# A change to a kernel

A Trainium2 kernel in raw Bass. Each change is traced through the code before it is run; then its result is given, and at the end why.

## The inputs

From the reference program:

~~~python
D_MODEL = 1024
BATCH = 1
SEQ = 256
DEPTH = 2
HEAD_DIM = 64
N_MIX_HEADS = D_MODEL // HEAD_DIM
CONV_WIDTH = D_MODEL // 4
CONV_GROUPS = CONV_WIDTH // HEAD_DIM
RET_HEADS = (N_MIX_HEADS - CONV_GROUPS) // 2
MOBA_HEADS = N_MIX_HEADS - CONV_GROUPS - RET_HEADS
RET_WIDTH = RET_HEADS * HEAD_DIM
MOBA_WIDTH = MOBA_HEADS * HEAD_DIM
IN_COLS = 4 * RET_WIDTH + 3 * MOBA_WIDTH + 3 * CONV_WIDTH
CONV_K = 3
RET_CHUNK = 128
MOBA_BLOCK = 256
MOBA_TOPK = 3
MOBA_Q_CHUNK = 16
REL_BUCKETS = 32
REL_MAX_DIST = 128
ROPE_BASE = 10000.0
D_FF = 256 * ((8 * D_MODEL // 3 + 255) // 256)
DN_ALPHA = (2.0 * DEPTH) ** 0.25
DN_BETA = (8.0 * DEPTH) ** -0.25
LN_EPS = 1e-5
F32 = jnp.float32
CTX_LEN = 256
GRID_W = 64
N_Q_HEADS = 8
N_KV_HEADS = 2
GQA_GROUP = N_Q_HEADS // N_KV_HEADS
Q_WIDTH = N_Q_HEADS * HEAD_DIM
KV_WIDTH = N_KV_HEADS * HEAD_DIM
CONV_WIDTH_2 = D_MODEL - Q_WIDTH
CONV_KERNEL = 31
IN_COLS_2 = Q_WIDTH + 2 * KV_WIDTH + 2 * CONV_WIDTH_2
Q_BLOCK = 128
def setup_inputs(seed=0):
    out = dict(first_inputs(seed))
    for name, value in second_inputs(seed + 1).items():
        if name != "x":
            out[name + "_2"] = value
    return out
def setup_inputs(seed=0):
    import zlib
    import numpy as np
    out = dict(_drawn_inputs(seed))
    spreads = {}
    factors = {'rel_bias': 3.522,
     'q_gain_2': 8.0,
     'k_gain_2': 8.0,
     'conv_b_2': 3.861,
     'ln_g_2': 4.602,
     'ln_b_2': 5.14,
     'beta_attn_2': 5.265,
     'beta_conv_2': 5.383,
     'final_g_2': 2.825}
    for name, (base, spread) in spreads.items():
        noise = np.random.default_rng([zlib.crc32(name.encode()), seed]).standard_normal(out[name].shape)
        drawn = base * np.exp(spread * noise) if base else spread * noise
        out[name] = __import__('jax').numpy.asarray(drawn.astype(out[name].dtype))
    for name, factor in factors.items():
        out[name] = (out[name] * factor).astype(out[name].dtype)
    return out
~~~

## The kernel

This version passes the check below. Parts that the changes do not touch are left out, as marked.

~~~python
from collections import namedtuple
from contextlib import ExitStack
import concourse.bass as bass
import numpy as np
from concourse import mybir
F32 = mybir.dt.float32
I32 = mybir.dt.int32
U32 = mybir.dt.uint32
ALU = mybir.AluOpType
ACT = mybir.ActivationFunctionType
AX = mybir.AxisListType.X
P = 128
D = 1024
S = 256
TT = S // P
DK = D // P
L = 2
# ... lines 18 to 34 left out
EH, EK, TOPK = 8, 128, 16
PICKS = EH * TOPK
WORDS = 6
N_EXP = EK * EK
LOW = -3.0e38
RING = 8
BESIDE = RING + TT
(SLOT_ROWS, SLOT_G, SLOT_PROJ, SLOT_KV, SLOT_W0B, SLOT_W1B, SLOT_W0A, SLOT_W1A,
 SLOT_W2A, SLOT_W2B, SLOT_W3A, SLOT_W3B) = range(12)
SLOT_FROM_TO = [(0, 72), (0, 76), (0, 76), (0, 76), (0, 256), (0, 256), (24, 256), (24, 256), (76, 256), (76, 256), (76, 256), (76, 256)]
SLOTS_OF_CHUNK = [(SLOT_W0A, SLOT_W0B), (SLOT_W1A,), (SLOT_W2A, SLOT_W2B), (SLOT_W3A, SLOT_W3B)]
PLACES = 8
Fetch = namedtuple("Fetch", ["slot", "place", "turn", "follows", "first"])
def ring_plan(n_rows):
    last, of_row, turns, in_place = [-1] * len(SLOT_FROM_TO), [], [0] * PLACES, [-1] * PLACES
    for n in range(n_rows):
        slot = min((i for i, (a, b) in enumerate(SLOT_FROM_TO) if a <= n < b), key=lambda i: (last[i], i))
        place = slot % PLACES
        of_row.append(Fetch(slot, place, turns[place], in_place[place], last[slot] < 0))
        last[slot] = in_place[place] = n
        turns[place] += 1
    return of_row, turns, last
ROW_AT, TURNS_TAKEN, LAST_USE = ring_plan(256)
NSCALE = 4
TAP_HEADS = 12
def taps_at(i):
# ... lines 61 to 66 stand in the diff
WCOL = 4096
MODS_N, MODP, MODW = 6, 4, D // 4
MOD_SETUP, MOD_BESIDE = 2, 6
# ... lines 70 to 72 left out
PAIRED = sum((a1 - a0) * nb for a0, a1, nb in PAIRED_ROWS)
# ... lines 74 to 77 left out
PER_LAYER = ("inputs_loaded rows_loaded late_rows_loaded stored groups_done dve_step silu_ready gates_loaded stat_ready "
             "root_ready norm_ready xT_ready cols_ready proj_ready conv_in_ready rot_ready qkT_ready max_ready probs_ready "
# ... lines 80 to 86 left out
        self.n, self.at = 0, {}
    def mark(self, *name):
        self.n += 1
        self.at[name] = self.n
# ... lines 91 to 93 left out
class Banks:
    def __init__(self, pe, banks):
        self.pe, self.banks, self.i, self.read_out = pe, banks, 0, {}
    def take(self, sem, value):
        b = self.banks[self.i % len(self.banks)]
        self.i += 1
        self.hold(b, sem, value)
# ... lines 101 to 108 left out
    def hold(self, b, sem, value):
        if b in self.read_out:
            self.pe.wait_ge(*self.read_out[b])
        self.read_out[b] = (sem, value)
# ... lines 113 to 126 left out
def program(nc, A, out):
    with ExitStack() as ctx:
        named = {}
        def sem(name):
            return ctx.enter_context(nc.semaphore(name))
        def sbuf(name, shape, dt=F32, at=None):
            named[name] = named.get(name, 0) + 1
            name += f"_{named[name]}" if named[name] > 1 else ""
            return (at or ctx).enter_context(nc.sbuf_tensor(name, shape, dt))
        mod_stored = [sem(f"mod_stored{i}") for i in range(2)]
        row_landed = [sem(f"row_landed{i}") for i in range(BESIDE)]
        pair_landed = [sem(f"pair_landed{i}") for i in range(PLACES)]
        first_loaded = [sem(f"first_loaded{i}") for i in range(WS)]
# ... lines 140 to 146 stand in the diff
        mod_loaded = [sem(f"mod_loaded{i}") for i in range(3)]
        mod_bias_loaded = sem("mod_bias_loaded")
        keys_loaded = sem("keys_loaded")
        up_loaded = [sem(f"up_loaded{i}") for i in range(UPS)]
        down_loaded = [sem(f"down_loaded{i}") for i in range(2)]
        left_used = sem("left_used")
# ... lines 153 to 159 stand in the diff
            return Signals(weights_loaded=[sem(f"weights_loaded{i}_{which}") for i in range(WS)],
                           **{name: sem(f"{name}_{which}") for name in PER_LAYER})
        layers = [layer_signals(l) for l in range(L)]
# ... lines 163 to 178 left out
        X = sbuf("X", [P, TT, D])
# ... lines 180 to 182 left out
        ROWS = sbuf("ROWS", [P, RING, D])
        H = sbuf("H", [P, TT, D])
        ACC = sbuf("ACC", [P, TT, D])
        PROD = sbuf("PROD", [P, D])
# ... lines 187 to 193 left out
        XF = X[:].rearrange("p t d -> p (t d)")
        MODB = XF[0:1, 0:D]
        MODS = XF[:, D:D + 2 * MODW].rearrange("p (i n) -> p i n", i=2)
        COEF = sbuf("COEF", [P, TT, PICKS])
        BASE = sbuf("BASE", [P, 1])
        IDXV = [COEF[:, 1, :].bitcast(I32), sbuf("IDXV", [P, PICKS], I32)[:]]
        KV = sbuf("KV", [P, 2 * D])
# ... lines 201 to 204 left out
        x_dram = A["x"].rearrange("o (t p) d -> p (o t) d", p=P)
        ctx_dram = A["ctx_2"].rearrange("o (t p) d -> p (o t) d", p=P)
        out_dram = out.rearrange("o (t p) d -> p (o t) d", p=P)
        one_by_one = A["peer_uv_2"].rearrange("l n (c d) -> (l n c) d", c=2)
        in_pairs = A["peer_uv_2"].rearrange("l n e -> (l n) e")
        def wview(name, l, o, n):
            return A[name][:, D * o:D * (o + n)].rearrange("l (p k n) -> l p k n", p=P, k=DK)[l]
# ... lines 212 to 215 left out
            def link(ins):
                ins.then_inc(s.dve_step, 1)
                dve.wait_ge(s.dve_step, count.next())
# ... lines 219 to 253 left out
        def small_rows(sp, l):
            sp.dma_start(COLR[0:TAPS2, :], A["conv_w_2"][l]).then_inc(small_loaded, 16)
            for i, name in enumerate(("conv_b_2", "beta_attn_2", "beta_conv_2")):
                sp.dma_start(COLR[TAPS2 + i:TAPS2 + i + 1, :], A[name].rearrange("(o l) n -> l o n", o=1)[l]).then_inc(small_loaded, 16)
            for i, name in enumerate(("q_gain_2", "k_gain_2")):
                sp.dma_start(GAIN[:, i, :], A[name].rearrange("(o l) n -> l o n", o=1)[l].to_broadcast([P, HD])).then_inc(gains_loaded, 16)
            for i, name in enumerate(("ln_g_2", "ln_b_2")):
                sp.dma_start(LNR[:, i, :], A[name].rearrange("(o l) n -> l o n", o=1)[l].to_broadcast([P, CW2])).then_inc(gains_loaded, 16)
        def raw_load(sp, l):
            sp.dma_start(RAW[0:3 * FT, :], A["ffn_conv_w"].rearrange("l k (f p) -> l (k f) p", p=P)[l]).then_inc(raw_loaded, 16)
            sp.dma_start(RAW[3 * FT:3 * FT + 6, :], A["conv_w"].rearrange("l k (f p) -> l (k f) p", p=P)[l]).then_inc(raw_loaded, 16)
        def pair_slot(n):
            slot = ROW_AT[n].slot
            if slot < SLOT_W0B:
                return B["EARLY"][slot]
            i, half = {SLOT_W0B: (0, 1), SLOT_W1B: (1, 1), SLOT_W0A: (0, 0), SLOT_W1A: (1, 0),
                       SLOT_W2A: (2, 0), SLOT_W2B: (2, 1), SLOT_W3A: (3, 0), SLOT_W3B: (3, 1)}[slot]
# ... lines 271 to 278 left out
        def beside_slot(l, n):
            i = (l * 2 * PICKS + n) % BESIDE
            return ROWS[:, i, :] if i < RING else ACC[:, i - RING, :]
# ... lines 282 to 298 stand in the diff
        def mod_piece(g, j):
            if MOD_HOME[g] in PIECES:
                return PIECES[MOD_HOME[g]][j].rearrange("p (k n) -> p k n", k=DK)
# ... lines 302 to 310 left out
        def mod_src(g):
            l, i = divmod(g, MODS_N)
            n = P * D * D // P
            return A["w_mod_2"][l, i * n:(i + 1) * n].rearrange("(p j k n) -> p j k n", p=P, j=MODP, k=DK)
# ... lines 315 to 322 left out
        def mod_bias(sp, g):
            l, i = divmod(g, MODS_N)
            sp.dma_start(mod_bias_row(g), A["b_mod_2"][l:l + 1, i * D:(i + 1) * D]).then_inc(mod_bias_loaded, 16)
        def mod_pe(pe, s, banks, groups, g):
            pe.wait_ge(mod_landed(g), 16 * sum(MODP if MOD_HOME[i] in PIECES else 1 for i in range(g + 1) if mod_landed(i) is mod_landed(g)))
# ... lines 328 to 358 left out
        def stream_buffers(ph, latent):
            B = {}
            B["KTC"] = KV[:, 0:L * KVH * S].rearrange("p (l h s) -> p l h s", l=L, h=KVH)
            B["VC"] = KV[:, L * KVH * S:KV_WORDS].rearrange("p (l t n) -> p l t n", l=L, t=TT)
            B["QR"] = sbuf("QR", [P, TT, QW + 2 * KVW], at=ph)
            B["T1"] = PROD[:, 0:TT * 320].rearrange("p (t n) -> p t n", t=TT)
            B["QKT"] = sbuf("QKT", [P, 2 * D], at=ph)
            B["QT"] = B["QKT"][:, 0:D].rearrange("p (k s) -> p k s", k=QH // 2)
            B["KT"] = B["QKT"][:, D:2 * D].rearrange("p (h s) -> p h s", h=KVH)
            B["V"] = sbuf("V", [P, 2 * TT, KVW], at=ph)
            if latent:
                B["SCALE"] = sbuf("SCALE", [P, NSCALE, P], at=ph)
            B["SUM"] = sbuf("SUM", [P, 2, TT * QH], at=ph)
            B["NMAX"] = sbuf("NMAX", [P, TT * QH], at=ph)
            B["BN"] = sbuf("BN", [P, TT, 8], at=ph)
            B["TV"] = sbuf("TV", [P, 2 * EH, TOPK], at=ph)
            B["PROJ2"] = sbuf("PROJ2", [P, 2 * D if latent else TT * QKV2], at=ph)
            B["PROJ"] = B["PROJ2"][:, 0:TT * QKV2].rearrange("p (t n) -> p t n", t=TT)
            B["COLC"] = sbuf("COLC", [P, CW2 // P, TAPS2 + 3], at=ph)
            B["MODC"] = sbuf("MODC", [P, 16], at=ph)
            B["ROW"] = [ACC[:, 0, :], ACC[:, 1, :], sbuf("ROW", [P, D], at=ph)[:]]
            AR = ROWS[:].rearrange("p k d -> p (k d)")
# ... lines 381 to 391 left out
            B["KEYS"] = B["PROJ2"][:, 0:1024]
            if latent:
                B["EARLY"] = [AR[:, 2 * D:4 * D], G[:, 0:2 * D], B["PROJ2"][:, 0:2 * D], KV[:, 0:2 * D]]
            B["TI"] = sbuf("TI", [P, 2 * EH, TOPK], U32, at=ph)
            B["TF"] = sbuf("TF", [P, 2 * EH, TOPK], at=ph)
# ... lines 397 to 428 left out
        def stream_pe_in(pe, s, banks, groups, B, beside=None, first=0, turned=0):
# ... lines 430 to 451 left out
            pe.wait_ge(s.rot_ready, 1)
# ... lines 453 to 540 left out
        def peer_pe(pe, s, banks, groups, B, heads, first=0):
# ... lines 542 to 581 left out
        def latent_mixer_pe(pe, s, banks, groups, B, first):
# ... lines 583 to 631 left out
            def product(name, t, c, sem, value):
# ... lines 633 to 636 left out
                b = banks.take(sem, value)
# ... lines 638 to 708 left out
        def stream_sp(sp, s, groups, B, l, who, beside=None, first=0, left=False, before=None):
# ... lines 710 to 715 left out
            def gates():
                for i in range(3):
                    sp.dma_start(B["ROW"][i], m[:, (2 + i) * D:(3 + i) * D].to_broadcast([P, D])).then_inc(s.gates_loaded, 16)
# ... lines 719 to 723 left out
            else:
                before()
                gates()
                if left:
                    sp.wait_ge(left_used, LEFT)
                    sp.dma_start(cs_dram[L - 1], H[:, 0, :]).then_inc(s.stored, 16)
                for c in range(4, 8):
                    last = {4: ("proj", 0, 1), 5: ("proj", 1, 1), 6: ("u", 3), 7: ("u", 7)}[c]
                    sp.wait_ge(s.groups_done, groups.of(*last))
                    late_chunk(c)
            sp.wait_ge(s.rot_ready, 1)
            for c in range(2):
                sp.dma_start(B["KEYS"].rearrange("p (h c d) -> p h c d", h=EH, c=2)[:, :, c, :],
                             A["peer_keys_2"][l][:, c].rearrange("h k d -> k h d")).then_inc(s.late_rows_loaded, 16)
# ... lines 738 to 757 left out
        def stream_act_in(act, s, groups, B, nk, beside=None, left=False, turned=0, rooted=0):
# ... lines 759 to 765 left out
            for j in range(8):
# ... lines 767 to 769 left out
                if left and j == 0:
                    act.wait_ge(left_used, 2)
# ... lines 772 to 864 left out
        def latent_mixer_act(act, s, groups, B, left):
# ... lines 866 to 911 left out
            if left:
# ... lines 913 to 923 left out
            for b in (2, 3):
                act.wait_ge(*groups.at["left", b])
# ... lines 926 to 959 left out
        def stream_pool(pool, s, groups, B, left=False):
            if left:
                for i in range(LEFT):
# ... lines 963 to 969 stand in the diff
            for k in range(TAPS2):
# ... lines 971 to 976 stand in the diff
                ins.then_inc(s.stat_ready, 1)
                cur["stat"] += 1
# ... lines 979 to 1010 left out
            stream_dve_norm(dve, s, norms, B, SRC, t)
        def left_sums(dve, i0, i1):
# ... lines 1013 to 1019 stand in the diff
            statistic, inverse, inverse_root, sum_squares = norms
            for t in range(TT):
                if t >= turned:
                    stream_dve_head(dve, s, norms, groups, B, SRC, t)
            if left:
                left_sums(dve, LEFT_SECOND, LEFT)
# ... lines 1026 to 1034 left out
            link(nc.vector.tensor_tensor(q, q, r[:, 0:TT * 10].rearrange("p (t h o) -> p t h o", t=TT, o=1).to_broadcast([P, TT, 10, HD]), ALU.mult))
            for i, (a, b) in enumerate(((0, 8), (8, 10))):
                gain = GAIN[:, i:i + 1, :].rearrange("p (t h) d -> p t h d", t=1)
                ins = nc.vector.tensor_tensor(q[:, :, a:b, :], q[:, :, a:b, :], gain.to_broadcast([P, TT, b - a, HD]), ALU.mult)
            link(ins)
            kdst = B["QR"][:, :, QW:].rearrange("p t (h c d) -> p t h c d", h=KVH, c=2)
            if latent:
                cos, sin = angles(C_COS2), angles(C_SIN2)
                for a, b in ((0, 8), (8, 10)):
# ... lines 1044 to 1048 left out
                    cb, sb_ = cos.to_broadcast([P, TT, n, 32]), sin.to_broadcast([P, TT, n, 32])
# ... lines 1050 to 1066 left out
            if latent:
                for h in range(KVH):
                    nc.vector.tensor_copy(B["KT"][:, h, 0:S], B["KTC"][:].rearrange("p l h s -> p (l h) s")[:, bass.ds(l * KVH + h, 1), :].rearrange("p o s -> p (o s)"))
                link(nc.vector.tensor_copy(B["V"][:, 0:TT, :], B["VC"][:].rearrange("p l t n -> p l (t n)")[:, bass.ds(l, 1), :].rearrange("p o n -> p (o n)").rearrange("p (t n) -> p t n", t=TT)))
            dve.sem_inc(s.rot_ready, 1)
# ... lines 1072 to 1088 left out
        def context_mixer_dve(dve, s, link, norms, groups, B, SRC):
# ... lines 1090 to 1092 left out
            def conv_norm(step):
# ... lines 1094 to 1104 left out
                else:
                    dve.wait_ge(s.conv_read, TT)
                    link(nc.vector.tensor_tensor(B["Y"], B["Y"], LNR[:, 0:1, :].to_broadcast([P, TT, CW2]), ALU.mult))
                    nc.vector.tensor_tensor(B["Y"], B["Y"], LNR[:, 1:2, :].to_broadcast([P, TT, CW2]), ALU.add).then_inc(s.act_in_ready, 1)
# ... lines 1109 to 1239 left out
        def search_for(dve, s, link, B, heads, latent, silus):
# ... lines 1241 to 1265 left out
            def packed(n, h0, h1, picks):
                tf, jf, ei, shift = B["TF"][:, 2 * h0:2 * h1, :], B["JF"][:, :, picks], B["EI"][:, 0:2, picks], B["J"][:, :, picks]
                word = B["TI"][:, 2 * h0:2 * h1, 0:WORDS].bitcast(F32)
                last = TOPK - 2 * WORDS
# ... lines 1270 to 1355 left out
        with ExitStack() as ph:
# ... lines 1357 to 1359 left out
            AR = ROWS[:].rearrange("p k d -> p (k d)")
# ... lines 1361 to 1409 left out
            def setup_sp(sp):
                s = layers[0]
                sp.dma_start(SCR[0:8, :], A["c_2"].rearrange("o (k p) -> (o k) p", p=P)).then_inc(s.inputs_loaded, 16)
                sp.dma_start(SCR[8:16, :], A["c_ctx_2"].rearrange("(k p) -> k p", p=P)).then_inc(s.inputs_loaded, 16)
                sp.dma_start(C[:], A["consts"]).then_inc(consts_loaded, 16)
                for g in range(MOD_SETUP):
                    mod_bias(sp, g)
                sp.dma_start(CX[:], ctx_dram).then_inc(ctx_loaded, 16)
# ... lines 1418 to 1425 left out
            def setup_act(act):
                s, groups = layers[0], of_setup
                act.dma_start(REL[0:REL_BUCKETS, :], A["rel_bias"]).then_inc(s.rows_loaded, 16)
                act.dma_start(BUCK, A["buckets"]).then_inc(s.rows_loaded, 16)
# ... lines 1430 to 1474 left out
            def context_pe(pe):
# ... lines 1476 to 1481 left out
                def beside(banks, i):
                    mod_pe(pe, s, banks, groups, MOD_SETUP + i)
                stream_pe_in(pe, s, banks, groups, BC, beside, first=1, turned=TT)
                context_mixer_pe(pe, s, banks, groups, BC, beside)
# ... lines 1486 to 1489 left out
            def context_sp(sp):
                s, groups = layers[1], of_context
                setup_sp(sp)
                def beside(late_chunk, gates):
# ... lines 1494 to 1509 left out
                stream_sp(sp, s, groups, BC, 0, 1, beside, first=1)
# ... lines 1511 to 1521 left out
                mod_bias(sp, 6)
                mod_load(sp, 7)
# ... lines 1524 to 1530 stand in the diff
                sp.wait_ge(s.groups_done, groups.of("mod", 6))
                mod_bias(sp, 7)
# ... lines 1533 to 1551 left out
            def context_act(act):
                s, groups = layers[1], of_context
                def beside(i):
                    mod_act(act, s, groups, MOD_SETUP + i)
                setup_act(act)
                stream_act_in(act, s, groups, BC, S, beside, rooted=TT)
                act.wait_ge(consts_loaded, 16)
                context_mixer_act(act, s, groups, BC, beside)
# ... lines 1560 to 1566 left out
            def context_dve(dve):
# ... lines 1568 to 1570 left out
                dve.wait_ge(ctx_loaded, 16)
# ... lines 1572 to 1593 left out
        with ExitStack() as ph:
            PROJ = sbuf("PROJ1", [P, TT, QKV1], at=ph)
            DEC = sbuf("DEC", [P, RET_H, 3 * P], at=ph)
            BIAS = G[:].rearrange("p (h n) -> p h n", h=MOBA_H)
            PP = sbuf("PP", [P, 4 * 3 * P], at=ph)
            CF = sbuf("CF", [P, 6 * S], at=ph)
            COLS = sbuf("COLS", [P, 3 * FT + 6], at=ph)
            ALPHAI = sbuf("ALPHAI", [P, P], at=ph)
            NM = sbuf("NM1", [P, 2 * MOBA_H], at=ph)
            SUM = sbuf("SUM1", [P, 2, 2 * MOBA_H], at=ph)
            BN = sbuf("BN1", [P, TT, 14], at=ph)
# ... lines 1605 to 1622 left out
            def ups_before(l, slot):
                return l * len(range(slot, PAIRS, UPS))
# ... lines 1625 to 1629 left out
            PROJ_CH = [(o, min(512, QKV1 - o)) for o in range(0, QKV1, 512)]
            CONV_CH = [(QKV1, 512), (QKV1 + 512, 256)]
            IN_CH = PROJ_CH + CONV_CH
# ... lines 1633 to 1639 stand in the diff
            of_first = [Groups() for _ in range(L)]
            def first_pe(pe):
                for l in range(L):
                    s, groups = layers[l], of_first[l]
                    banks = Banks(pe, [0, 1, 2, 3])
                    if l == 0:
# ... lines 1646 to 1652 stand in the diff
                    b = banks.take(s.cols_ready, 1)
                    nc.tensor.transpose(PS[:, b, 0:3 * FT + 6], RAW[:], ident[0:3 * FT + 6, 0:3 * FT + 6]).then_inc(
                        s.groups_done, groups.mark("cols"))
                    for i, (c, t) in enumerate(PROJ_ORDER):
                        n = PROJ_CH[c][1]
                        if i in TURNS:
# ... lines 1659 to 1661 left out
                            for j in range(2):
                                b = banks.take(s.xT_ready, u * 2 + j + 1)
                                for k in range(4):
                                    o = (4 * j + k) * P
                                    ins = nc.tensor.transpose(PS[:, b, k * P:(k + 1) * P], X[:, u, o:o + P], ident)
# ... lines 1667 to 1688 left out
                    pe.wait_ge(s.rot_ready, 1)
# ... lines 1690 to 1752 left out
                    for t in range(TT):
# ... lines 1754 to 1761 left out
                        if t == 1:
                            pe.wait_ge(beside_used, 2 * PICKS * l + EARLY + TURNED + (RET_H + MOBA_H) * PER_HEAD + LATE)
# ... lines 1764 to 1795 left out
            def first_sp(sp):
                for l in range(L):
# ... lines 1798 to 1808 left out
                    last = [("proj", c, 1) for c in range(NPC)]
                    if l == 0:
                        sp.dma_start(DEC[:].rearrange("p h n -> p (h n)"), A["decay"]).then_inc(tables_loaded, 16)
                        sp.dma_start(G[:], bias_dram).then_inc(tables_loaded, 16)
                    for c in range(4, 10):
                        sp.wait_ge(s.groups_done, groups.of(*last[c - 4]))
# ... lines 1815 to 1856 left out
                    if l == 0:
                        sp.wait_ge(beside_used, 2 * PICKS)
                        sp.dma_start(cs_dram[l], PROD[:]).then_inc(s.stored, 16)
            def first_act(act):
# ... lines 1861 to 1872 left out
                for l in range(L):
# ... lines 1874 to 1892 left out
                    act.wait_ge(s.rot_ready, 1)
# ... lines 1894 to 1925 left out
                    for i in range(PAIRS):
                        if i == len(DOTS) - 1:
                            act.wait_ge(beside_used, 2 * PICKS * l + PICKS)
# ... lines 1929 to 1937 left out
            def first_dve(dve):
# ... lines 1939 to 1941 left out
                for l in range(L):
# ... lines 1943 to 1948 left out
                    taken = {"dots": 0, "sums": 0}
                    def dots(n, h):
                        for m in range(taken["dots"], taken["dots"] + n):
                            beside_in(dve, l, m)
                            nc.vector.tensor_tensor_reduce(beside_slot(l, m), beside_slot(l, m), h, 1.0, 0.0, ALU.mult, ALU.add,
                                                           DOT[:, 0, m:m + 1]).then_inc(beside_used, 1)
                        taken["dots"] += n
                    def sums(n):
                        for m in range(taken["sums"], taken["sums"] + n):
                            slot, coef, total = beside_slot(l, PICKS + m), COEF[:, 0, m:m + 1], H[:, 0, :] if l else PROD[:]
                            beside_in(dve, l, PICKS + m)
                            if m == 0:
                                nc.vector.tensor_scalar(total, slot, coef, None, ALU.mult).then_inc(beside_used, 1)
                            else:
                                dve.wait_ge(beside_used, 2 * PICKS * l + PICKS + m)
                                nc.vector.scalar_tensor_tensor(total, slot, coef, total, ALU.mult, ALU.add).then_inc(beside_used, 1)
                        taken["sums"] += n
# ... lines 1966 to 1978 left out
                    ins.then_inc(s.rot_ready, 1)
                    dots(TURNED, in_psum)
                    dve.wait_ge(s.conv_in_ready, 6)
                    dve.wait_ge(s.rot_ready, 1)
# ... lines 1983 to 1993 left out
                    if l == 0:
                        dve.wait_ge(tables_loaded, 32)
# ... lines 1996 to 2005 left out
                    def spread(ap):
                        return ap.rearrange("p (t h o) -> p t h o", t=TT, o=1).to_broadcast([P, TT, RET_H, HD])
# ... lines 2008 to 2046 left out
                    def norm(t, halves, i, rows):
# ... lines 2048 to 2053 left out
                        for n in range(2):
                            ins = nc.vector.tensor_scalar(X[:, t, n * 512:(n + 1) * 512], halves(n), BN[:, t, 12:13],
# ... lines 2056 to 2058 left out
                        link(nc.vector.tensor_tensor(X[:, t, :], X[:, t, :], PROJ[:, 0, rows:rows + D], ALU.mult))
                        nc.vector.tensor_tensor(X[:, t, :], X[:, t, :], PROJ[:, 1, rows:rows + D], ALU.add).then_inc(s.h_ready, 1)
                    dve.wait_ge(s.late_rows_loaded, 32)
                    for t in range(TT):
                        for c in range(2):
                            dve.wait_ge(s.groups_done, groups.of("mix", c, t))
                            cols = slice(c * 512, (c + 1) * 512)
                            nc.vector.scalar_tensor_tensor(X[:, t, cols], X[:, t, cols], ALPHA, PS[:, groups.at["mix", c, t, "bank"], :],
                                                           ALU.mult, ALU.add).then_inc(s.mix_read, 1)
                        dve.wait_ge(s.mix_read, 2 * t + 2)
                        norm(t, lambda n: X[:, t, n * 512:(n + 1) * 512], 1 + t, 0)
                    dve.wait_ge(s.catT_ready, 4)
                    nc.vector.memset(APAD[:, :, :, 0:2], 0.0).then_inc(s.conv_done, 1)
                    def rows_beside(i):
                        if i < len(DOTS):
                            dots(DOTS[i], H[:, l, :])
                        else:
                            if i == len(DOTS):
                                dve.wait_ge(s.gelu_ready, 1)
                                link(nc.vector.tensor_tensor(COEF[:, 0, :], DOT[:, 0, :], WGT[:, l, :], ALU.mult))
                            sums(SUMS[l][i - len(DOTS)])
# ... lines 2080 to 2101 left out
                    for i in range(PAIRS):
                        hidden(i, i % 2)
                    sums(BEHIND)
# ... lines 2105 to 2111 stand in the diff
                        norm(t, lambda n: PS[:, 4 + 2 * t + n, :], 3 + t, D)
                        if t == 0 and l + 1 < L:
                            dve.wait_ge(cleared, 2)
                            columns(l + 1)
                        if l + 1 == L:
# ... lines 2117 to 2123 stand in the diff
                            pool.wait_ge(layers[1].groups_done, of_context.of("mod", L * MODS_N - 1))
                            clear_layer(pool, 0)
                        if l == 0 and n in (0, 2):
                            pool.wait_ge(layers[1].picks_ready, 1 + n // 2)
                        if l == 0 and n == RING:
# ... lines 2129 to 2134 left out
                        if l * 2 * PICKS + n >= BESIDE:
                            pool.wait_ge(beside_used, l * 2 * PICKS + n - BESIDE + 1)
                        index = IDX[:, l, :] if n < PICKS else IDXV[l]
                        nc.gpsimd.indirect_dma_start(
                            beside_slot(l, n), None, one_by_one, bass.IndirectOffsetOnAxis(index[:, n % PICKS:n % PICKS + 1], 0),
                        ).then_inc(row_landed[(l * 2 * PICKS + n) % BESIDE], 16)
        AR = ROWS[:].rearrange("p k d -> p (k d)")
        KX = AR[:, 0:2 * D].rearrange("p (t d) -> p t d", t=TT)
        KS = AR[:, 2 * D:4 * D].rearrange("p (t d) -> p t d", t=TT)
# ... lines 2144 to 2152 left out
        def keys_pe_rows(pe, s, banks, groups):
            pe.wait_ge(s.norm_ready, 2 * TT)
            transposes(pe, s, banks, groups, "kxT", lambda t, k: KS[:, t, k * P:(k + 1) * P], DK, s.xT_ready, 8)
# ... lines 2156 to 2162 left out
        def keys_pe_turn(pe, s, banks, groups):
            pe.wait_ge(s.rot_ready, 2)
            transposes(pe, s, banks, groups, "kT", lambda t, k: KD[:, t, k].rearrange("p c d -> p (c d)"), KVH, s.qkT_ready, 3)
        def keys_sp(sp, s, B):
            sp.wait_ge(s.picks_ready, TT * EH)
            sp.wait_ge(s.stored, 16)
            for dst, src in ((KX, cx_dram.rearrange("p (t d) -> p t d", t=TT)), (KS, cs_dram.rearrange("t p d -> p t d")),
                             (KGATE, mod_dram[0, 1:2, 5 * D:6 * D].to_broadcast([P, D])),
                             (GAIN[:, 1, :], A["k_gain_2"][1:2, :].to_broadcast([P, HD])),
# ... lines 2172 to 2187 left out
            act.wait_ge(s.groups_done, groups.of("kT", 0))
            nc.scalar.copy(B["KTC"][:, 1], PS[:, groups.at["kT", 0, "bank"], :].rearrange("p (k s) -> p k s", k=KVH)).then_inc(s.qkT_ready, 1)
        def keys_dve(dve, s, link, groups, B, statistic, inverse, step):
# ... lines 2191 to 2196 stand in the diff
                    ins = nc.vector.tensor_tensor_reduce(PROD[:], KX[:, t, :], KX[:, t, :], 1.0, 0.0, ALU.mult, ALU.add, st[:, 0, t:t + 1])
                    if t == 0:
                        link(ins)
                statistic(ins)
            elif step == 1:
                r = inverse(8, TT)
                for t in range(TT):
                    nc.vector.tensor_scalar(KS[:, t, :], KX[:, t, :], r[:, t:t + 1], None, ALU.mult).then_inc(s.norm_ready, 1)
# ... lines 2205 to 2214 left out
            else:
                r = inverse(9, TT * KVH)
                link(nc.vector.tensor_tensor(k4, k4, r[:, 0:4].rearrange("p (t h o) -> p t h o", t=TT, o=1).to_broadcast([P, TT, KVH, HD]), ALU.mult))
                for c in range(2):
                    ins = nc.vector.tensor_tensor(KD[:, :, :, c, :], k4, GAIN[:, 1:2, :].rearrange("p (t o) d -> p t o d", t=1).to_broadcast([P, TT, KVH, HD]), ALU.mult)
                ins.then_inc(s.rot_ready, 1)
# ... lines 2221 to 2228 left out
        def group_of(g):
            return 0 if g < TOPK else 1 if g < 2 * TOPK else g // (2 * TOPK) + 1
# ... lines 2231 to 2237 stand in the diff
                    s, groups = layers[l], of_layer[l]
                    if l == 0:
# ... lines 2240 to 2283 left out
            def latent_sp(sp):
                for l in range(L):
# ... lines 2286 to 2292 stand in the diff
                    stream_sp(sp, s, groups, B, l, 0, first=1, left=l == 0, before=before)
                    sp.wait_ge(s.h_ready, TT)
                    sp.dma_start(B["ROW"][2], mod_dram[l][0:1, 5 * D:6 * D].to_broadcast([P, D])).then_inc(s.rows_loaded, 16)
                    if l == 0:
                        keys_sp(sp, s, B)
                    if l + 1 < L:
                        sp.wait_ge(s.rot_ready, 2)
                        small_load(sp, l + 1, 0)
                        pair_in(sp, l, TT * PICKS - 1)
# ... lines 2302 to 2308 stand in the diff
                sp.wait_ge(out_stored, 16 * TT)
            def latent_act_head(act):
                act.wait_ge(cleared, 3)
                stream_act_head(act, layers[0], of_layer[0], B, 0)
            def latent_act(act):
                for l in range(L):
                    s, groups = layers[l], of_layer[l]
                    stream_act_in(act, s, groups, B, 2 * S, left=l == 0, turned=1)
# ... lines 2317 to 2321 left out
                    for n in range(TT * PICKS):
# ... lines 2323 to 2349 left out
                        nc.scalar.activation(COEF[:, t, one], DOT[:, t, one], ACT.Copy, scale=WGT[:, t, one]).then_inc(s.coef_ready, 1)
# ... lines 2351 to 2353 left out
                        nc.scalar.activation(SCALE[:, n % NSCALE, :], ident, ACT.Copy, scale=COEF[:, t, one]).then_inc(s.scale_ready, 1)
                root(act, layers[L - 1], 1, 9, 1.0 / D, 1)
            links, norms = [], []
            def latent_dve_head(dve, t):
# ... lines 2358 to 2362 left out
                stream_dve_stat(dve, norms[0], X, t)
# ... lines 2364 to 2367 left out
                stream_dve_norm(dve, layers[0], norms[0], B, X, t)
            def latent_dve(dve):
# ... lines 2370 to 2376 stand in the diff
                    statistic, inverse = norms[l][0:2]
                    stream_dve_in(dve, s, link, norms[l], groups, B, X, l, True, 1 + l, left=l == 0, turned=TT - l)
                    within, later = latent_mixer_dve(dve, s, link, norms[l], groups, B, X)
# ... lines 2380 to 2383 left out
                    def onto_stream(t):
                        dve.wait_ge(s.rows_loaded, 16)
                        sums = PS[:, SUMS2[t]:SUMS2[t] + 2, :].rearrange("p n d -> p (n d)")
                        dve.wait_ge(s.scaled_rows_used, (t + 1) * PICKS)
                        link(nc.vector.tensor_tensor(ACC[:, t, :], sums, B["ROW"][2], ALU.mult))
                        nc.vector.tensor_tensor(X[:, t, :], X[:, t, :], ACC[:, t, :], ALU.add).then_inc(s.sums_added, 1)
# ... lines 2390 to 2393 left out
                    for n in range(TT * PICKS):
# ... lines 2395 to 2410 left out
                        if l + 1 == L and n == FINAL_STAT:
                            stream_dve_stat(dve, norms[l], X, 0)
                        if l + 1 == L and n == FINAL_NORM:
                            final(0)
                        if l + 1 < L and n == NEXT_STAT:
                            dve.wait_ge(cleared, 4)
                            stream_dve_stat(dve, norms[l + 1], X, 0)
                        if l + 1 < L and n == NEXT_NORM:
                            stream_dve_norm(dve, layers[l + 1], norms[l + 1], B, X, 0)
# ... lines 2420 to 2424 left out
                stream_dve_stat(dve, norms[L - 1], X, 1)
                final(1)
            def latent_pool(pool):
                for l in range(L):
                    s, groups = layers[l], of_layer[l]
                    stream_pool(pool, s, groups, B, left=l == 0)
                    free = {SLOT_ROWS: [(s.conv_ready, 2)], SLOT_G: [(s.rot_ready, 1), (s.act_in_ready, TT)],
                            SLOT_PROJ: [(s.rot_ready, 1), (s.groups_done, groups.of("keys", 1))], SLOT_KV: [(s.rot_ready, 1)],
# ... lines 2433 to 2436 left out
                    for n in range(TT * PICKS):
# ... lines 2438 to 2445 left out
                        if fetch.first:
                            for which, count in free[fetch.slot]:
                                pool.wait_ge(which, count)
                        nc.gpsimd.indirect_dma_start(
                            pair_slot(n), None, in_pairs, bass.IndirectOffsetOnAxis(IDX[:, t, m:m + 1], 0),
# ... lines 2451 to 2547 left out
~~~

## The check

Each version is built for the chip and then run in the instruction-level simulator with its race detector on. The run must end, and the outputs must be finite and agree with the reference within bounds. A version can fail by a data race, a semaphore race, a deadlock, NaN or inf, wrong values, a read of memory that it has not written, or a refusal by the build. The simulator fills memory that was never written with NaN and refuses most reads of bytes that still belong to an earlier tile.

## Change 1, to the kernel above

~~~diff
--- before.py
+++ after.py
@@ -61,6 +61,11 @@
     return range(TAPS2 * i // TAP_HEADS, TAPS2 * (i + 1) // TAP_HEADS)
 LEFT = 26
 LEFT_FIRST, LEFT_SECOND = 5, 8
+POOLED, POOLED_SLOTS = 10, 3
+BESIDE_ROWS = L * 2 * PICKS - LEFT - POOLED
+def left_slot(i):
+    return i if i < RING else 2 + (i - RING) % (RING - 2)
+ROWS_LANDED = [len(range(i, BESIDE_ROWS, BESIDE)) + sum(left_slot(j) == i for j in range(LEFT)) for i in range(BESIDE)]
 FOUND = [(0, 0, 1), (0, 1, 2)] + [(t, 2 * q, 2 * q + 2) for t in range(TT) for q in range(4) if t + q]
 UPS = 3
 WS = 4
@@ -140,7 +145,6 @@
         raw_loaded = sem("raw_loaded")
         small_loaded = sem("small_loaded")
         gains_loaded = sem("gains_loaded")
-        x_loaded = sem("x_loaded")
         cleared = sem("cleared")
         consts_loaded = sem("consts_loaded")
         mod_read = sem("mod_read")
@@ -153,7 +157,8 @@
         beside_used = sem("beside_used")
         ctx_loaded = sem("ctx_loaded")
         tables_loaded = sem("tables_loaded")
-        final_loaded = sem("final_loaded")
+        pooled = sem("pooled")
+        pool_scaled = sem("pool_scaled")
         final_ready = sem("final_ready")
         out_stored = sem("out_stored")
         def layer_signals(which):
@@ -282,17 +287,42 @@
         def beside_in(engine, l, n):
             n += l * 2 * PICKS
             engine.wait_ge(row_landed[n % BESIDE], 16 * (n // BESIDE + 1))
-        def left_slot(i):
-            return i if i < RING else 2 + (i - RING) % (RING - 2)
         def left_in(engine, i):
             slot = left_slot(i)
-            beside = (L * 2 * PICKS - LEFT - 1 - slot) // BESIDE + 1
+            beside = (BESIDE_ROWS - 1 - slot) // BESIDE + 1
             engine.wait_ge(row_landed[slot], 16 * (beside + (1 if i < RING else 2 + (i - RING) // (RING - 2))))
         def left_fetch(i):
             m = PICKS - LEFT + i
             nc.gpsimd.indirect_dma_start(
                 ROWS[:, left_slot(i), :], None, one_by_one, bass.IndirectOffsetOnAxis(IDXV[L - 1][:, m:m + 1], 0),
             ).then_inc(row_landed[left_slot(i)], 16)
+        def pooled_row(B, j):
+            return (KV[:, 0:D], KV[:, D:2 * D], B["PROJ2"][:, D:2 * D])[j % POOLED_SLOTS]
+        def pooled_fetch(B, j):
+            m = PICKS - LEFT - POOLED + j
+            nc.gpsimd.indirect_dma_start(
+                pooled_row(B, j), None, one_by_one, bass.IndirectOffsetOnAxis(IDXV[L - 1][:, m:m + 1], 0),
+            ).then_inc(row_landed[j % POOLED_SLOTS], 16)
+        def pooled_sums(pool, s, B):
+            total = B["FG"][:]
+            pool.wait_ge(s.rot_ready, 1)
+            for j in range(POOLED_SLOTS - 1):
+                pooled_fetch(B, j)
+            for j in range(POOLED):
+                if j:
+                    pool.wait_ge(pooled, j)
+                if j + POOLED_SLOTS - 1 < POOLED:
+                    pooled_fetch(B, j + POOLED_SLOTS - 1)
+                slot, m = j % POOLED_SLOTS, PICKS - LEFT - POOLED + j
+                pool.wait_ge(row_landed[slot], 16 * (ROWS_LANDED[slot] + j // POOLED_SLOTS + 1))
+                coef = COEF[:, 0, m:m + 1]
+                if j == 0:
+                    nc.gpsimd.tensor_scalar(total, pooled_row(B, j), coef, None, ALU.mult).then_inc(pooled, 1)
+                else:
+                    nc.gpsimd.tensor_scalar(pooled_row(B, j), pooled_row(B, j), coef, None, ALU.mult).then_inc(pool_scaled, 1)
+                    pool.wait_ge(pool_scaled, j)
+                    nc.gpsimd.tensor_tensor(total, pooled_row(B, j), total, ALU.add).then_inc(pooled, 1)
+            pool.wait_ge(pooled, POOLED)
         def mod_half(g):
             s0 = {LOWER: 0, UPPER: 2}[MOD_HOME[g]]
             return W[:, s0:s0 + 2, :].rearrange("p s n -> p (s n)").rearrange("p (j k n) -> p j k n", j=MODP, k=DK)
@@ -963,7 +993,7 @@
                     if i >= RING:
                         pool.wait_ge(left_used, i - RING + 3)
                     else:
-                        last = L * 2 * PICKS - LEFT - 1
+                        last = BESIDE_ROWS - 1
                         pool.wait_ge(beside_used, last - (last - left_slot(i)) % BESIDE + 1)
                     left_fetch(i)
             pool.wait_ge(s.cols_ready, 1)
@@ -971,6 +1001,8 @@
                 if k in (0, 16):
                     pool.wait_ge(s.groups_done, groups.of(*{0: ("xT", TT - 1, 1), 16: ("u", 7)}[k]))
                 nc.gpsimd.tensor_scalar(diag(k), ident, B["COLC"][:, 3, k:k + 1], None, ALU.mult).then_inc(s.diag_ready, 1)
+            if left:
+                pooled_sums(pool, s, B)
         def norm_steps(dve, s, link):
             cur = {"stat": 0}
             def statistic(ins):
@@ -1013,7 +1045,7 @@
             for i in range(i0, i1):
                 m = PICKS - LEFT + i
                 left_in(dve, i)
-                dve.wait_ge(*((left_used, i) if i else (beside_used, L * 2 * PICKS - LEFT)))
+                dve.wait_ge(*((left_used, i) if i else (beside_used, BESIDE_ROWS)))
                 nc.vector.scalar_tensor_tensor(H[:, 0, :], ROWS[:, left_slot(i), :], COEF[:, 0, m:m + 1], H[:, 0, :], ALU.mult, ALU.add
                                                ).then_inc(left_used, 1)
         def stream_dve_in(dve, s, link, norms, groups, B, SRC, l, latent, stage, left=False, turned=0):
@@ -1524,7 +1556,7 @@
                 sp.wait_ge(s.groups_done, groups.of("pq", TT - 1, 1))
                 mod_load(sp, 8)
                 mod_stored_to(sp, 5)
-                sp.dma_start(X[:], x_dram).then_inc(x_loaded, 16)
+                sp.dma_start(X[:], x_dram).then_inc(ctx_loaded, 16)
                 sp.wait_ge(s.groups_done, groups.of("ps", TT - 1, 1, 1))
                 sp.wait_ge(layers[0].stored, 16)
                 bias_sp(sp)
@@ -1633,7 +1665,7 @@
             NPC = len(PROJ_CH)
             EARLY, TURNED, PER_HEAD, LATE = 42, 6, 2, 24
             DOTS = [8, 12, 12]
-            SUMS = [[15] * 8, [13] * 3 + [12] * 5]
+            SUMS = [[15] * 8, [12] + [11] * 7]
             BEHIND = 2
             PROJ_ORDER = [(c, t) for t in range(TT) for c in range(3)] + [(c, t) for c in range(3, NPC) for t in range(TT)]
             TURNS = {0: 0, 2: 1}
@@ -1646,7 +1678,7 @@
                         pe.wait_ge(cleared, 1)
                         pe.wait_ge(layers[1].act_out_ready, 1 + TT)
                         pe.wait_ge(layers[1].weights_spread, TT)
-                        pe.wait_ge(x_loaded, 16)
+                        pe.wait_ge(ctx_loaded, 2 * 16)
                     else:
                         pe.wait_ge(cleared, 2)
                     pe.wait_ge(raw_loaded, 16 * 2 * (l + 1))
@@ -2105,7 +2137,7 @@
                     dve.wait_ge(s.rows_loaded, 32)
                     for t in range(TT):
                         if t:
-                            sums(PICKS - (LEFT if l else 0) - taken["sums"])
+                            sums(PICKS - (LEFT + POOLED if l else 0) - taken["sums"])
                             if l:
                                 left_sums(dve, 0, LEFT_FIRST)
                         dve.wait_ge(s.groups_done, groups.of(*(("down_first",), ("down", PAIRS - 1))[t]))
@@ -2117,7 +2149,7 @@
                             latent_dve_head(dve, t)
             def first_pool(pool):
                 for l in range(L):
-                    fetches = 2 * PICKS - (LEFT if l else 0)
+                    fetches = 2 * PICKS - (LEFT + POOLED if l else 0)
                     for n in range(fetches):
                         if l == 0 and n == 2:
                             pool.wait_ge(raw_loaded, 16 * 2)
@@ -2191,6 +2223,8 @@
             k4 = KVS[:, :, 0:KVW].rearrange("p t (h d) -> p t h d", h=KVH)
             if step == 0:
                 dve.wait_ge(keys_loaded, 16 * 6)
+                dve.wait_ge(pooled, POOLED)
+                link(nc.vector.tensor_tensor(KS[:, L - 1, :], KS[:, L - 1, :], B["FG"][:], ALU.add))
                 link(nc.vector.tensor_tensor(KS, KS, KGATE.rearrange("p (o d) -> p o d", o=1).to_broadcast([P, TT, D]), ALU.mult))
                 link(nc.vector.tensor_tensor(KX, KX, KS, ALU.add))
                 for t in range(TT):
@@ -2231,7 +2265,7 @@
         with ExitStack() as ph:
             B = stream_buffers(ph, True)
             SCALE = B["SCALE"]
-            FG = sbuf("FG", [P, D], at=ph)
+            FG = B["FG"] = sbuf("FG", [P, D], at=ph)
             of_layer = [Groups() for _ in range(L)]
             def latent_pe(pe):
                 for l in range(L):
@@ -2286,7 +2320,7 @@
                     s, groups = layers[l], of_layer[l]
                     def before():
                         if l == 0:
-                            sp.wait_ge(beside_used, L * 2 * PICKS - LEFT)
+                            sp.wait_ge(beside_used, BESIDE_ROWS)
                         else:
                             sp.wait_ge(layers[0].sums_added, TT)
                     sp.wait_ge(cleared, 3 + l)
@@ -2302,7 +2336,7 @@
                         for c in range(WS):
                             sp.wait_ge(s.scaled_rows_used, max(LAST_USE[i] for i in SLOTS_OF_CHUNK[c]) + 1)
                             first_load(sp, c, L + l + 1)
-                sp.dma_start(FG[:], A["final_g_2"].rearrange("(o n) -> o n", o=1).to_broadcast([P, D])).then_inc(final_loaded, 16)
+                sp.dma_start(FG[:], A["final_g_2"].rearrange("(o n) -> o n", o=1).to_broadcast([P, D])).then_inc(tables_loaded, 16)
                 for t in range(TT):
                     sp.wait_ge(final_ready, t + 1)
                     sp.dma_start(out_dram[:, t, :], X[:, t, :]).then_inc(out_stored, 16)
@@ -2370,7 +2404,7 @@
                 def final(t):
                     r = norms[L - 1][1](8 + t, 1)
                     if t == 0:
-                        dve.wait_ge(final_loaded, 16)
+                        dve.wait_ge(tables_loaded, 3 * 16)
                     nc.vector.scalar_tensor_tensor(X[:, t, :], X[:, t, :], r[:, 0:1], FG[:], ALU.mult, ALU.mult).then_inc(final_ready, 1)
                 for l in range(L):
                     s, groups, link = layers[l], of_layer[l], links[l]
~~~

### Trace

1. The hunks, in order.
- Constants: `POOLED, POOLED_SLOTS = 10, 3`, `BESIDE_ROWS`, a module-level `left_slot`, and `ROWS_LANDED`.
- Semaphores: `x_loaded` and `final_loaded` go; `pooled` and `pool_scaled` come.
- `left_in` uses `BESIDE_ROWS`. New `pooled_row` (two halves of `KV`, upper half of `PROJ2`), `pooled_fetch` and `pooled_sums` (total in `FG`).
- `stream_pool` uses the new last row and calls `pooled_sums` after the diagonals. `left_sums` waits for `BESIDE_ROWS`.
- The X load increments `ctx_loaded`; `first_pe` waits for 32.
- `SUMS[1]`, the total in the `sums` remainder and `fetches` shrink by 10.
- `keys_dve` step 0 adds `FG` to `KS[:, L - 1, :]`.
- `FG` enters `B`. SP's `before` uses `BESIDE_ROWS`. The final gain load increments `tables_loaded`; `final` waits for 48.

2. Counts. `BESIDE_ROWS` = 512 - 26 - 10 = 476. Pool at l=1 issues 256 - 36 = 220 fetches, and 256 + 220 = 476. DVE does 128 dots and 128 - 36 = 92 sums: 256 + 220 = 476 increments of `beside_used`. `SUMS[1]` is 12 + 77 = 89, `BEHIND` gives 91, and the remainder call does 1. The list keeps eight entries. The waits for 476 are exactly reachable.

3. Coverage. Sums take picks 0..91; `pooled_fetch` takes m = 92..101; left rows take 102..127. Every pick is used once.

4. Left rows after the shift. The last beside row is 475. For slot 0, 475 - 5 = 470, so the wait is for 471, its last user. For slot 6, 475 - 9 = 466, wait 467. In `left_in`, slot 0 gives 475//10 + 1 = 48, then 49 times 16; slot 6 gives 47, then 48 times 16. Both match the number of landings. Row 8 reuses slot 2 after `left_used` 3; row 14 reuses it after 9. Those reuse lines remain correct.

5. `ROWS_LANDED`. Slots 0 and 1: 48 beside plus 1 left = 49. Slot 2: 48 plus i = 2, 8, 14, 20, which is 52. Pooled waits for slot 0 are 16 times 50, 51, 52, 53 (j = 0, 3, 6, 9); for slot 1, 50..52; for slot 2, 53..55 (j = 2, 5, 8). Could a left landing meet a pooled wait, or the reverse? `pool.wait_ge(s.rot_ready, 1)` precedes the first pooled fetch, and DVE runs `left_sums(dve, LEFT_SECOND, LEFT)` before `dve.sem_inc(s.rot_ready, 1)`, having waited for every left landing. The uses are separated.

6. The pooled ring by hand. Rows 0 and 1 are fetched first. At j=0 row 2 goes to the third, fresh place. At j=1, `pool.wait_ge(pooled, 1)` precedes fetch 3 into place 0, whose row 0 has been used. At j=7, wait 7, fetch 9 into place 0, last used by row 6. At j=8 and 9 nothing is fetched. Only one fetch per place semaphore is in flight, which satisfies the Trainium skill's DMA page on sharing a semaphore between DMAs.

7. Pool arithmetic. Row j is scaled in place after its landing wait; `pool_scaled` reaches j before the add, and `pooled` reached j before the add reads `total`. The Trainium skill's GPSIMD page says completion waits are needed only where another core's partitions are read; here even same-partition dependencies carry waits. All operands are SBUF fp32; the pointer-scalar form already appears in the diagonals, and `tensor_tensor` is an ordinary Pool operation. The last line waits for 10.

8. Is `KV` free? The latent layer's readers of `KTC` and `VC` are the DVE copies before `rot_ready`; the last one is linked, and VectorE is a strict FIFO. Pool's pair fetches list `SLOT_KV` free at that same signal. `KTC[:, 1]` is written later by the key turn, after the picks, and the picks' rows come after `pooled_sums` on Pool. SP does not touch `KV` in between in the printed lines.

9. Is `PROJ2[:, D:2 * D]` free? It holds PROJ words 1024..1535, tile 1's columns 256..767. SP loads `KEYS` into words 0..1023 after `rot_ready`, so the two writers are disjoint. `SLOT_PROJ` needs only `rot_ready` plus the key matmuls, which read the lower half. Lines 1050 to 1066, with the copies out of PROJ, are left out; the existing SP overwrite after `rot_ready` shows the same tensor released there. The pair fetches into this half follow `pooled` = 10 in Pool's program.

10. `COEF[:, 0, 92..101]` was previously done with earlier. Who overwrites it? ACT's `nc.scalar.activation(COEF[:, t, one]...` depends on a dot of a pair row, and no pair row is fetched until Pool has passed `pooled` = 10. The printed code gives no other write. `IDXV[L - 1]` is its own tensor; the printed latent fetches use `IDX`. The search lines are partly left out.

11. `FG`. Its first write is the complete `[P, D]` product at j=0, after the latent `rot_ready`, when PE, ACT and DVE have moved into the latent phase. DVE reads it after `dve.wait_ge(pooled, POOLED)`. SP's final gain load comes after layer 0's `sp.wait_ge(s.rot_ready, 2)`, whose second increment follows key step 0. No overwrite comes too early.

12. The value. `cs_dram[l]` holds the row sum for context tile l, and tile 1 comes from `H[:, 0, :]`. `KS[:, 1, :]` receives the missing ten products before the gate multiply. `keys_loaded` orders the load, and `link` orders the add before the multiply. Only summation order changes.

13. Merged semaphores. `ctx_loaded` reaches 16 from CX; the X load is issued after context projection groups that depend on DVE's wait for 16, so X cannot serve that wait. PE's wait for 32 needs both. `tables_loaded` has two printed increments waited at 32, then the final load long after, waited at 48. Other uses would be in left-out lines; none is printed. The semaphore total is unchanged, and no SBUF is added.

14. Deadlock? Pool waits for `rot_ready` after issuing all left fetches and diagonals; DVE's path to it needs those left rows but no pooled row. DVE's `pooled` wait lies after the picks and keys load, while Pool needs nothing from that point. No cycle appears.

15. Weighing: the riskiest access is the early reuse of `KV` and the upper `PROJ2`, closed by `pool.wait_ge(s.rot_ready, 1)` and by `pool.wait_ge(pooled, POOLED)` on the far side. The residual risk is an unprinted alias or reader. The forecast is a pass.

Verdict before the run: it passes the check (chance of passing: 82 in 100).

### Result

The version passed the check. It also gave the right result on a Trainium2 chip.

## Why change 1 passed

A near version failed with a data race:

~~~text
RaceCondition: Single-core race (core 0)
WRITE(KV) without proper synchronization with prior op READ(KV) which is Pool instruction #598, but this WRITE is only synchronized with Pool instructions through #597. The current op is SDMA packets on SWDGE queue 0 (qPoolDynamic) engines 0,1,2,3,4,5,6,7,8,9,10,11,12,13,14,15 (#515 on engine 0).
Prior Instruction I-20606 :  PL TensorTensor wait:S[pool_scaled]>=9 out=[dt.float32@FG_set:[[1024, 128], [1, 1024]]] in=[dt.float32@KV_set:[[2048, 128], [1, 1024]], dt.float32@FG_set:[[1024, 128], [1, 1024]]] op=AluOpType.add  update:S[pooled]++1
[cut]
~~~

From that version to this one:

~~~diff
--- before.py
+++ after.py
@@ -323,4 +323,5 @@
                     pool.wait_ge(pool_scaled, j)
                     nc.gpsimd.tensor_tensor(total, pooled_row(B, j), total, ALU.add).then_inc(pooled, 1)
+            pool.wait_ge(pooled, POOLED)
         def mod_half(g):
             s0 = {LOWER: 0, UPPER: 2}[MOD_HOME[g]]
~~~

The riskiest place is the reuse of `KV` after the pooled rows. `pooled_row` puts row 9 in `KV[:, 0:D]` (9 % 3 = 0), and `SLOT_KV` later covers `KV[:, 0:2 * D]` with a pair fetch whose printed release is only `(s.rot_ready, 1)`. That signal comes before the pooled rows start, so it says nothing about the last read.

Inside the loop, `pool.wait_ge(pooled, j)` reaches only 9, which covers rows 0 to 8. The last add is covered by the closing `pool.wait_ge(pooled, POOLED)`, and every pair fetch follows it on Pool.

The near version lacks exactly that line. Its message names the read: `TensorTensor wait:S[pool_scaled]>=9`, Pool instruction #598, reading `KV`. The write is SDMA packets on SWDGE queue 0, synchronized with Pool only through #597. Issue order on Pool does not order the DMA's write behind the add. The deciding rule comes from the message, and it fits the skill's GPSIMD page, where completion gates only what waits on the instruction's semaphore. The packets being those of the `SLOT_KV` fetch is likely; the message does not name the source line.

This version passed in the simulator and gave the right result on the chip. The near version on a chip: not run.

The trace in hindsight. The forecast was right. Step 15 decided it, naming the early reuse of `KV` and `pool.wait_ge(pooled, POOLED)` "on the far side"; step 6 had shown row 9 in place 0.
Step 7 is false in "completion waits are needed only where another core's partitions are read". The page gives that case as one hazard, not the sole one, and the message demands a wait before a DMA overwrites what a Pool add reads.
The recounted numbers hold: 476, 92, 89, 471, 467, 49, 52, and waits up to 16 times 53, 52 and 55.
Steps 9, 10 and 13 leaned on left-out lines (1050 to 1066, the search, other semaphore uses). The pass settles those doubts for this program.

To carry over. When rows are streamed through buffers that a later indirect DMA on the same Pool queue overwrites, check that a wait covers the last compute read before that DMA. The ring's own waits stop one short, at `POOLED` - 1.
